# A change to a kernel

A Trainium2 kernel in raw Bass. Each change is traced through the code before it is run; then its result is given, and at the end why.

## The inputs

From the reference program:

~~~python
D_MODEL = 1024
BATCH = 1
SEQ = 256
DEPTH = 2
CTX_LEN = 256
GRID_W = 64
HEAD_DIM = 64
A_Q_HEADS = 6
A_KV_HEADS = 2
F_GROUPS = 4
F_GROUP_CH = 64
C_Q_HEADS = 6
C_KV_HEADS = 2
WINDOW = 128
Q_BLOCK = 128
ROPE_THETA = 10000.0
AXIS_ROT = HEAD_DIM // 2
D_FF = -(-8 * D_MODEL // (3 * 256)) * 256
NORM_EPS = 1e-6
NEG_INF = -1e30
Q_A_W = A_Q_HEADS * HEAD_DIM
KV_A_W = A_KV_HEADS * HEAD_DIM
F_W = F_GROUPS * F_GROUP_CH
Q_C_W = C_Q_HEADS * HEAD_DIM
KV_C_W = C_KV_HEADS * HEAD_DIM
IN_WIDTH = Q_A_W + 2 * KV_A_W + F_W + Q_C_W + 2 * KV_C_W
MIX_WIDTH = Q_A_W + F_W + Q_C_W
NEG_INF_2 = -1e30
FORCE_SCORE = 1e6
DA_HEADS = 4
DA_HEAD_DIM = 64
DA_V_DIM = 2 * DA_HEAD_DIM
SSM_HEADS = 8
SSM_HEAD_DIM = 64
SSM_D_INNER = SSM_HEADS * SSM_HEAD_DIM
SSM_GROUPS = 2
SSM_STATE = 128
SSM_CONV = 4
SSM_CHUNK = 256
SSM_CONV_CH = SSM_D_INNER + 2 * SSM_GROUPS * SSM_STATE
NSA_HEADS = 8
NSA_KV_GROUPS = 2
NSA_HEAD_DIM = 64
NSA_CMP_BLOCK = 32
NSA_CMP_STRIDE = 16
NSA_SEL_BLOCK = 64
def setup_inputs(seed=0):
    out = dict(first_inputs(seed))
    for name, value in second_inputs(seed + 1).items():
        if name != "x":
            out[name + "_2"] = value
    return out
def setup_inputs(seed=0):
    import zlib
    import numpy as np
    out = dict(_drawn_inputs(seed))
    spreads = {}
    factors = {'g_mix': 2.932,
     'q_norm': 2.96,
     'k_norm': 3.81,
     'sink': 64.0,
     'nsa_q_gain_2': 4.528,
     'nsa_k_gain_2': 5.41,
     'mla_cq_gain_2': 3.252,
     'mla_qn_gain_2': 3.255,
     'mla_qr_gain_2': 3.277,
     'mla_kn_gain_2': 3.705,
     'mla_kr_gain_2': 4.889}
    for name, (base, spread) in spreads.items():
        noise = np.random.default_rng([zlib.crc32(name.encode()), seed]).standard_normal(out[name].shape)
        drawn = base * np.exp(spread * noise) if base else spread * noise
        out[name] = jnp.asarray(drawn.astype(out[name].dtype))
    for name, factor in factors.items():
        out[name] = (out[name] * factor).astype(out[name].dtype)
    return out
~~~

## The kernel

This version passes the check below. Parts that the changes do not touch are left out, as marked.

~~~python
import math
import numpy as np
import concourse.bass as bass
from concourse import mybir
F32 = mybir.dt.float32
F32R = mybir.dt.float32r
U32 = mybir.dt.uint32
ALU = mybir.AluOpType
ACT = mybir.ActivationFunctionType
AX_X = mybir.AxisListType.X
P = 128
T = 256
NT = T // P
D = 1024
KT = D // P
HD = 64
# ... lines 17 to 20 left out
NEG = -1e30
# ... lines 22 to 24 left out
PC = 256
A_COLS = 1536
# ... lines 27 to 30 left out
def pack(fields):
    at, where = 0, {}
# ... lines 33 to 38 left out
ROWS1, N_ROWS1 = pack([("q_norm", 2 * HD), ("k_norm", 2 * HD), ("sink", 12), ("g_final", D)])
# ... lines 40 to 43 left out
CON1, N_CON1 = pack([("window", NT * 2 * T), ("dft_seq", NT * 2 * T), ("dft_cos", P), ("dft_sin", P),
# ... lines 45 to 49 left out
class Signal:
    def __init__(self, nc, name):
        self.sem, self.base = nc.alloc_semaphore(name), 0
    def __call__(self, n):
        return self.sem, self.base + n
    def passed(self, n):
        self.base += n
class Chain:
    def __init__(self, eng, steps):
        self.eng, self.steps = eng, steps
    def __call__(self, ins):
        ins.then_inc(self.steps.sem, 1)
        self.steps.passed(1)
        self.eng.wait_ge(*self.steps(0))
class Stream:
    def __init__(self, src, n, width):
        self.src, self.n, self.width = src, n, width
class Program:
    def __init__(self, nc, ap):
        self.nc, self.ap = nc, ap
        def sb(name, *shape):
            return nc.alloc_sbuf_tensor(name, [P, *shape], F32)
# ... lines 72 to 75 left out
        self.proj = sb("proj", NT, 2056)
        self.projc = sb("projc", NT, A_COLS)
        self.big = sb("big", 24 * T)
# ... lines 79 to 86 left out
        self.work = sb("work", 3072)
# ... lines 88 to 90 left out
        self.con = sb("con", N_CON)
        self.xn = self.big[:, 4096:6144].rearrange("p (t d) -> p t d", t=NT)
        self.mod_rows = nc.dram_tensor("mod_rows", (2, 6 * D), F32, kind="Internal").ap()
        self.ident = sb("ident", P)
        self.mod = sb("mod", 4 * KT, 2)
        self.scl = sb("scl", 2, 2, KT)
        self.small = sb("small", 256)
        self.neg_half = sb("neg_half", 4 * SSM_H)
        self.slot = sb("slot", NT, 2 * NE + 2)
# ... lines 100 to 108 stand in the diff
        self.w_lo = [Signal(nc, f"w_lo{i}") for i in range(3)]
        self.w_used = [Signal(nc, f"w_used{i}") for i in range(3)]
        self.names = {}
        self.meansq, self.rstd, self.roots = Signal(nc, "meansq_ready"), Signal(nc, "rstd_ready"), 0
        self.streams, self.stream_at = [], 0
        self.used = 0
        self.preloaded = 0
    def sig(self, name):
        if name not in self.names:
            self.names[name] = Signal(self.nc, name)
        return self.names[name]
    def con_at(self, where, name, *shape):
        a, b = where[name]
        v = self.con[:, a:b]
        return v if not shape else v.rearrange("p (a b) -> p a b", a=shape[0])
    def row(self, where, name, i=0, n=None):
        a, b = where[name]
        n = n or b - a
        return self.rows[:, a + i * n:a + i * n + n]
# ... lines 128 to 130 left out
    def load_chunk(self, sp, stream, c, g, turn=0, wait=True):
# ... lines 132 to 134 left out
        src = self.ap[stream.src]
        src = src[c] if isinstance(c, int) else src[bass.ds(c, 1)].rearrange("o p f -> (o p) f")
# ... lines 137 to 161 left out
    def wait_chunk(self, pe, g, turn=0):
        pe.wait_ge(self.slot_loaded[g % RING].sem, 16 * turn + 16 * (g // RING + 1))
def load_small(p, jobs):
    done = p.sig("small_loaded")
    with p.nc.Block(no_gpsimd_drain=True) as block:
        @block.scalar
        def _(act):
            for dst, src in jobs:
                act.dma_start(dst, src).then_inc(done.sem, 16)
            act.wait_ge(*done(16 * len(jobs)))
        @block.vector
        def _(dve):
            chain = Chain(dve, p.sig("dve_chain"))
            chain(dve.memset(p.neg_half[:], -0.5))
    done.passed(16 * len(jobs))
def start_loads(p, act, loads):
    for dst, src in loads:
        act.dma_start(dst, src).then_inc(p.sig("small_loaded").sem, 16)
# ... lines 180 to 186 left out
def adaln(p, l, loads):
# ... lines 188 to 193 left out
    turned, rows_out = p.sig("ada_turned"), p.sig("mod_rows_out")
# ... lines 195 to 200 left out
    with nc.Block(no_gpsimd_drain=True) as block:
        @block.sync
        def _(sp):
            p.load_stream(sp)
        @block.scalar
        def _(act):
            act.dma_start(mrow, p.ap["b_ada"][l:l + 1, :].broadcast_to([2, 6 * D])).then_inc(bias_in.sem, 16)
            act.activation(p.small[:, 16:32], p.col("c", 0, 16), ACT.Exp, scale=-1.0).then_inc(silu_e.sem, 1)
            act.wait_ge(*sc_kept(1))
            act.activation(scH, scT, ACT.Copy).then_inc(sc_hi.sem, 1)
            for q in range(2 * n):
# ... lines 212 to 218 left out
                act.activation(p.wH[:, b, :], p.ring[:, g % RING, (q % 2) * PIECE:(q % 2 + 1) * PIECE],
                               ACT.Copy).then_inc(p.w_hi[b].sem, 1)
# ... lines 221 to 225 left out
        def _(pe):
# ... lines 227 to 243 left out
            mm.then_inc(turned.sem, 1)
# ... lines 245 to 298 left out
def rstd_of(p, chain, dve, src, n, junk, out):
    heads = src.shape[1]
# ... lines 301 to 305 left out
def norm_rows(p, chain, eng, src, gains, junk, on_pool=False):
    parts, tiles, heads, n = src.shape
    first = 224 if on_pool else 0
    st = p.small[:, first:first + tiles * heads]
# ... lines 310 to 328 left out
def rope_rows(chain, eng, src, cos, sin, tmp):
    parts, tiles, heads, n = src.shape
# ... lines 331 to 338 left out
def heads_of(proj, a, n, d=HD):
    return proj[:, :, a:a + n * d].rearrange("p t (h d) -> p t h d", h=n)
def head_norm(p, chain, dve, src, gain, junk, stat):
    parts, heads, n = src.shape
    st = stat[:, 0:heads]
# ... lines 344 to 346 left out
def rope(chain, dve, src, cos, sin, tmp):
    parts, heads, n = src.shape
# ... lines 349 to 357 left out
def norm_src(p, src, scale, bias=None, loads=()):
    nc = p.nc
    xn, h = p.xn, p.work[:, 0:KT * T].rearrange("p (k t) -> p k t", k=KT)
    normed, turned, kept, hi, lo = (p.sig("x_normed"), p.sig("x_turned"), p.sig("h_kept"), p.sig("src_hi_ready"),
                                    p.sig("src_ready"))
    with nc.Block(no_gpsimd_drain=True) as block:
        @block.vector
        def _(dve):
            chain = Chain(dve, p.sig("dve_chain"))
            st = p.small[:, 0:NT]
# ... lines 368 to 385 left out
        def _(pool):
            rsqrts(p, pool, [NT])
        @block.scalar
        def _(act):
            act.activation(p.work[:, D:2 * D], src[:, 1, :], ACT.Square,
                           accum_out=p.small[:, 1:2]).then_inc(p.sig("square_sum").sem, 1)
            start_loads(p, act, loads)
            act.wait_ge(*p.rstd(0))
            act.activation(xn[:, 1, :], src[:, 1, :], ACT.Identity, scale=p.small[:, 1:2]).then_inc(normed.sem, 1)
            for k in range(KT):
                act.wait_ge(*kept(k + 1))
                act.activation(p.srcH[:, k, :], h[:, k, :], ACT.Copy).then_inc(hi.sem, 1)
            end_loads(p, act, loads)
        @block.tensor
        def _(pe):
            pe.wait_ge(*normed(NT))
            for k in range(KT):
                for t in range(NT):
                    mm = pe.transpose(p.ps[k][:, t * P:t * P + P], xn[:, t, k * P:k * P + P], p.ident[:, :])
                mm.then_inc(turned.sem, 1)
# ... lines 406 to 409 left out
def turn(p, groups):
    turned, kept_v, kept_a = p.sig("group_turned"), p.sig("group_kept_dve"), p.sig("group_kept_act")
    n = len(groups)
    with p.nc.Block(no_gpsimd_drain=True) as block:
        @block.tensor
        def _(pe):
            for j, (sources, _) in enumerate(groups):
                if j >= 4:
                    pe.wait_ge(*(kept_a if j % 2 else kept_v)((j - 4) // 2 + 1))
                for i, s in enumerate(sources):
                    parts, w = s.shape
                    mm = pe.transpose(p.ps[j % 4][0:w, i * P:i * P + parts], s, p.ident[0:parts, 0:parts])
                mm.then_inc(turned.sem, 1)
        @block.vector
        def _(dve):
            for j in range(0, n, 2):
                sources, dst = groups[j]
                dve.wait_ge(*turned(j + 1))
                dve.tensor_copy(dst, p.ps[j % 4][0:sources[0].shape[1], 0:dst.shape[1]]).then_inc(kept_v.sem, 1)
        @block.scalar
        def _(act):
            for j in range(1, n, 2):
                sources, dst = groups[j]
                act.wait_ge(*turned(j + 1))
                act.activation(dst, p.ps[j % 4][0:sources[0].shape[1], 0:dst.shape[1]],
                               ACT.Copy).then_inc(kept_a.sem, 1)
    turned.passed(n)
    kept_v.passed((n + 1) // 2)
    kept_a.passed(n // 2)
# ... lines 439 to 443 left out
        mm = pe.matmul(out, al, bh, start=False, stop=stop and i == n - 1, skip_group_check=True)
# ... lines 445 to 457 left out
    with p.nc.Block(no_gpsimd_drain=True) as block:
        @block.scalar
        def _(act):
            act.activation(p.sideH[:], p.side[:], ACT.Copy).then_inc(hi.sem, 1)
        @block.vector
        def _(dve):
            chain = Chain(dve, p.sig("dve_chain"))
            dve.wait_ge(*hi(1))
            chain(dve.tensor_tensor(p.sideL[:], p.side[:], p.sideH[:].bitcast(F32), ALU.subtract))
# ... lines 467 to 470 left out
        mm = products(pe, p.ps[0][:, m * NE:m * NE + NE],
                      [((p.srcH[:, k, ms], p.srcL[:, k, ms]), (p.sideH[:, k, :], p.sideL[:, k, :]))
                       for k in range(KT)], True, True)
    return mm
def linear(p, src, n_tok, n_feat=0, out=None, out_feat=None, residual=None, gate=None, side=None,
           out_at=None, loads=(), beside=None):
# ... lines 477 to 483 left out
    with nc.Block(no_gpsimd_drain=True) as block:
        @block.sync
        def _(sp):
            p.load_stream(sp)
        if beside is not None:
            @block.gpsimd
            def _(pool):
                beside(pool, taken)
# ... lines 492 to 587 left out
def ffn(p, residual, gate=None, loads=()):
# ... lines 589 to 606 left out
    def at(signal, turn, k):
# ... lines 608 to 610 left out
    with nc.Block(no_gpsimd_drain=True) as block:
        @block.sync
        def _(sp):
            p.load_stream(sp)
        @block.scalar
        def _(act):
# ... lines 617 to 619 left out
            def step(c, turn):
# ... lines 621 to 623 left out
                if c:
# ... lines 625 to 627 left out
                    act.activation(ex[:, (c - 1) % 2, :], p.ps[4 + (c - 1) % 2][:, 0:T], ACT.Exp,
                                   scale=-1.0).then_inc(exp_ready.sem, 1)
# ... lines 630 to 711 left out
def attention(p, items):
    n = len(items)
    scores, negmax, probs = p.sig("scores_ready"), p.sig("negmax_ready"), p.sig("probs_ready")
    masked, sunk = p.sig("probs_masked"), p.sig("sink_ready")
    pt_ready, pt_kept, pv, done = p.sig("pt_ready"), p.sig("pt_kept"), p.sig("pv_ready"), p.sig("attn_out")
    S = p.work[:, 0:1024].rearrange("p (b n) -> p b n", b=2)
    E = p.work[:, 1024:2048].rearrange("p (b n) -> p b n", b=2)
    PT = p.work[:, 2048:3072].rearrange("p (b n) -> p b n", b=2)
    has_valid = any(it.get("valid") is not None for it in items)
    def sinks(n):
        return sum(it.get("sink") is not None for it in items[:n])
# ... lines 723 to 726 left out
    with p.nc.Block(no_gpsimd_drain=True) as block:
        @block.tensor
        def _(pe):
            for i in range(n + 2):
                if i < n:
                    if i >= 2:
                        pe.wait_ge(*probs(i - 1))
                    qk = items[i]["qk"]
# ... lines 735 to 737 left out
                if 1 <= i <= n:
                    j = i - 1
                    pe.wait_ge(*(masked if has_valid else probs)(j + 1))
                    if j >= 2:
                        pe.wait_ge(*pt_kept(j - 1))
# ... lines 743 to 745 left out
                    mm.then_inc(pt_ready.sem, 1)
                if i >= 2:
                    j = i - 2
                    pe.wait_ge(*pt_kept(j + 1))
                    if j >= 2:
                        pe.wait_ge(*done(j - 1))
# ... lines 752 to 755 left out
                    mm.then_inc(pv.sem, 1)
        @block.vector
        def _(dve):
            chain = Chain(dve, p.sig("dve_chain"))
            for i in range(n + 2):
                if i < n:
                    it, st = items[i], p.stat[:, i % 4, :]
                    dve.wait_ge(*scores(i + 1))
                    s = p.ps[i % 2][:, 0:nk(i)]
                    if it.get("mask") is not None:
                        if i >= 2:
                            dve.wait_ge(*probs(i - 1))
                        chain(dve.tensor_tensor(S[:, i % 2, 0:nk(i)], s, it["mask"], ALU.add))
                        s = S[:, i % 2, 0:nk(i)]
                    chain(dve.tensor_reduce(st[:, 0:1], s, AX_X, ALU.max))
                    if it.get("sink") is not None:
                        chain(dve.tensor_scalar(st[:, 0:1], st[:, 0:1], it["scale"], it["sink"], ALU.mult, ALU.max))
                        dve.tensor_scalar(st[:, 1:2], st[:, 0:1], -1.0, None, ALU.mult).then_inc(negmax.sem, 1)
                    else:
                        dve.tensor_scalar(st[:, 1:2], st[:, 0:1], -it["scale"], None, ALU.mult).then_inc(negmax.sem, 1)
                    if has_valid:
                        dve.wait_ge(*probs(i + 1))
                        e = E[:, i % 2, 0:nk(i)]
                        dve.tensor_tensor(e, e, it["valid"], ALU.mult).then_inc(masked.sem, 1)
                if i >= 2:
                    it, st = items[i - 2], p.stat[:, (i - 2) % 4, :]
                    dve.wait_ge(*pv(i - 1))
                    if it.get("sink") is not None:
                        dve.wait_ge(*sunk(sinks(i - 1)))
                        chain(dve.tensor_tensor(st[:, 2:3], st[:, 2:3], st[:, 3:4], ALU.add))
                    chain(dve.reciprocal(st[:, 0:1], st[:, 2:3]))
                    dve.tensor_scalar(it["out"], p.ps[4 + i % 2][:, 0:it["out"].shape[1]], st[:, 0:1], None,
                                      ALU.mult).then_inc(done.sem, 1)
        @block.scalar
        def _(act):
            for i in range(n + 1):
                if i < n:
                    it, st = items[i], p.stat[:, i % 4, :]
                    act.wait_ge(*negmax(i + 1))
                    if it.get("sink") is not None:
                        act.activation(st[:, 3:4], it["sink"], ACT.Exp, bias=st[:, 1:2]).then_inc(sunk.sem, 1)
                    if i >= 2:
                        act.wait_ge(*pt_ready(i - 1))
                    s = p.ps[i % 2][:, 0:nk(i)] if it.get("mask") is None else S[:, i % 2, 0:nk(i)]
                    act.activation(E[:, i % 2, 0:nk(i)], s, ACT.Exp, bias=st[:, 1:2], scale=it["scale"],
                                   accum_out=st[:, 2:3]).then_inc(probs.sem, 1)
                if i >= 1:
                    j = i - 1
                    act.wait_ge(*pt_ready(j + 1))
                    if j >= 2:
                        act.wait_ge(*pv(j - 1))
                    w = blocks(j)
                    act.activation(PT[0:w[0], j % 2, 0:len(w) * P], p.ps[2 + j % 2][0:w[0], 0:len(w) * P],
                                   ACT.Copy).then_inc(pt_kept.sem, 1)
# ... lines 810 to 814 left out
def heads_to_T(src, first, count, dst, d=HD):
    groups = []
    for h in range(0, count, 2):
        hs = range(h, min(h + 2, count))
        groups.append(([src[:, t, first + a * d:first + a * d + d] for a in hs for t in range(NT)],
                       dst(h, len(hs))))
    return groups
# ... lines 822 to 825 left out
        chain, junk = pool_chain(p, pool), p.work[:, 1024:3072]
# ... lines 827 to 832 left out
def ctx_heads1(p, proj, l, queries):
    gains = [(0, 6, p.row(ROWS1, "q_norm", l, HD)), (6, 2, p.row(ROWS1, "k_norm", l, HD))]
    src = heads_of(proj, 0, 8) if queries else heads_of(proj, 6 * HD, 2)
    with p.nc.Block(no_gpsimd_drain=True) as block:
        @block.gpsimd
        def _(pool):
            rsqrts(p, pool, [16 if queries else 4])
        @block.vector
        def _(dve):
            norm_rows(p, Chain(dve, p.sig("dve_chain")), dve, src,
                      gains if queries else [(0, 2, gains[1][2])], p.work[:])
def fourier(p, proj):
# ... lines 845 to 848 left out
    with p.nc.Block(no_gpsimd_drain=True) as block:
# ... lines 850 to 862 left out
        def _(dve):
            for c in range(2):
                dve.wait_ge(*seq_done(c + 1))
                dve.tensor_copy(A[:, c, :], p.ps[c][:, :]).then_inc(seq_kept.sem, 1)
            for c in range(2):
                dve.wait_ge(*out_done(c + 1))
                dve.tensor_copy(p.oT[:, 3 + c, :], p.ps[2 + c][:, 0:T]).then_inc(out_kept.sem, 1)
    for s in (seq_done, seq_kept, out_done, out_kept):
        s.passed(2)
def o_groups(p, cuts):
    out = []
    for i in range(0, len(cuts), 2):
        two = cuts[i:i + 2]
        assert len(two) == 1 or two[1][0] == two[0][0] + 1
        out.append(([f(t) for _, f in two for t in range(NT)],
# ... lines 878 to 914 stand in the diff
    turn(p, o_groups(p, [(0, cut(0)), (1, cut(P))]) + o_groups(p, [(2, cut(2 * P))])
         + o_groups(p, [(5, cut(896)), (6, cut(896 + P))]) + o_groups(p, [(7, cut(896 + 2 * P))]))
    linear(p, p.oT, 4, residual=residual, gate=gate, loads=loads)
def block1(p, first_loads, last_loads):
    x, ctx = p.x, p.ctx
    px = p.proj[:, :, 0:A_COLS]
    pc = p.projc[:]
    for l in range(2):
        adaln(p, l, first_loads if l == 0 else ())
        norm_src(p, x, p.scl[:, 0, 0, :], p.mod[:, 0:8, 0])
        linear(p, None, 6, out=px, loads=[gate_load(p, 0, 0), gate_load(p, 1, 0)])
        norm_src(p, ctx, p.scl[:, 0, 1, :], p.mod[:, 0:8, 1])
        if l == 0:
            linear(p, None, 6, out=pc, beside=x_heads1(p, px, l))
# ... lines 929 to 936 stand in the diff
        norm_src(p, x, p.scl[:, 1, 0, :], p.mod[:, 16:24, 0])
        ffn(p, x, p.gates[:, 1, :], loads=[gate_load(p, 0, 1)] if l == 0 else last_loads)
        if l == 0:
            block1_attention(p, pc, l, False)
            fourier(p, pc)
            block1_mix_out(p, pc, ctx, p.gates[:, 0, :], loads=[gate_load(p, 1, 1)])
            norm_src(p, ctx, p.scl[:, 1, 1, :], p.mod[:, 16:24, 1])
            ffn(p, ctx, p.gates[:, 1, :])
    with p.nc.Block(no_gpsimd_drain=True) as block:
        @block.gpsimd
        def _(pool):
            rsqrts(p, pool, [NT])
        @block.vector
        def _(dve):
            norm_rows(p, Chain(dve, p.sig("dve_chain")), dve, x[:].unsqueeze(2),
                      [(0, 1, p.row(ROWS1, "g_final"))], p.work[:])
# ... lines 953 to 956 left out
def silu_by_parts(p, jobs):
    e = p.sig("silu_exp")
    with p.nc.Block(no_gpsimd_drain=True) as block:
        @block.scalar
        def _(act):
            for v, s in jobs:
                act.activation(s, v, ACT.Exp, scale=-1.0).then_inc(e.sem, 1)
        @block.vector
        def _(dve):
            chain = Chain(dve, p.sig("dve_chain"))
            for i, (v, s) in enumerate(jobs):
                dve.wait_ge(*e(i + 1))
                silu_rest(chain, dve, v, s)
# ... lines 970 to 972 left out
        chain, junk = pool_chain(p, pool), p.work[:, 1024:3072]
# ... lines 974 to 979 left out
def diff_attention(p):
    proj = p.proj
# ... lines 982 to 984 left out
    with p.nc.Block(no_gpsimd_drain=True) as block:
        @block.vector
        def _(dve):
            chain = Chain(dve, p.sig("dve_chain"))
            lr = p.row(ROWS2, "da_lam").rearrange("p (a b d) -> p a b d", a=2, b=2)
            prod = p.work[:, 0:128].rearrange("p (a d) -> p a d", a=2)
            chain(dve.tensor_tensor(prod, lr[:, :, 0, :], lr[:, :, 1, :], ALU.mult))
            dve.tensor_reduce(p.small[:, 36:38], prod, AX_X, ALU.add).then_inc(dots_ready.sem, 1)
            dve.wait_ge(*dots_ready(1))
            dve.wait_ge(*exp_ready(1))
            chain(dve.tensor_tensor(lam, p.small[:, 38:39], p.small[:, 39:40], ALU.subtract))
            chain(dve.tensor_scalar(lam, lam, LAM_INIT, None, ALU.add))
        @block.scalar
        def _(act):
            act.wait_ge(*dots_ready(1))
            act.activation(p.small[:, 38:40], p.small[:, 36:38], ACT.Exp).then_inc(exp_ready.sem, 1)
    exp_ready.passed(1)
    dots_ready.passed(1)
    qT = p.big[:, 0:8 * T].rearrange("p (h n) -> p h n", h=8)
    kT = p.big[:, 12 * T:20 * T].rearrange("p (h n) -> p h n", h=8)
# ... lines 1005 to 1007 left out
    items = []
    for h in range(4):
        for c in range(2):
            for t in range(NT):
                n = (t + 1) * P
                items.append(dict(qk=[(qT[0:HD, 2 * h + c, t * P:t * P + P], kT[0:HD, 2 * h + c, 0:n])],
                                  v=[proj[:, b, 1024 + h * P:1024 + h * P + P] for b in range(t + 1)],
                                  mask=p.con_at(CON2, "causal", NT)[:, t, 0:n], scale=HD ** -0.5,
                                  out=proj[:, t, (2 * h + c) * P:(2 * h + c) * P + P]))
    attention(p, items)
    with p.nc.Block(no_gpsimd_drain=True) as block:
        @block.gpsimd
        def _(pool):
            rsqrts(p, pool, [4 * NT])
        @block.vector
        def _(dve):
            chain = Chain(dve, p.sig("dve_chain"))
            w = p.work[:, 1024:2048].rearrange("p (t c) -> p t c", t=NT)
            for t in range(NT):
                o = proj[:, t, 0:1024].rearrange("p (h c d) -> p h c d", h=4, c=2)
                wt = w[:, t, :].rearrange("p (h d) -> p h d", h=4)
                chain(dve.tensor_scalar(wt, o[:, :, 1, :], lam, None, ALU.mult))
                chain(dve.tensor_tensor(wt, o[:, :, 0, :], wt, ALU.subtract))
            norm_rows(p, chain, dve, heads_of(w, 0, 4, P), [(0, 4, p.row(ROWS2, "subln"))], p.work[:])
            chain(dve.tensor_scalar(proj[:, :, 0:512], w, 1.0 - LAM_INIT, None, ALU.mult))
def mamba(p):
# ... lines 1034 to 1042 left out
    def convolve(eng, chain, tiles, on_pool=False):
# ... lines 1044 to 1055 left out
    with nc.Block(no_gpsimd_drain=True) as block:
        @block.vector
        def _(dve):
            chain = Chain(dve, p.sig("dve_chain"))
            bias = p.row(ROWS2, "dt_bias").unsqueeze(1).broadcast_to([P, NT, 8])
# ... lines 1061 to 1079 left out
        def _(pool):
            convolve(pool, pool_chain(p, pool), range(6, KT), True)
        @block.scalar
        def _(act):
            act.wait_ge(*dt_u(1))
            act.activation(ex, u, ACT.Exp).then_inc(dt_e.sem, 1)
            act.activation(neg_a[:, 0, :], p.row(ROWS2, "a_log"), ACT.Exp).then_inc(dt_e.sem, 1)
# ... lines 1087 to 1098 left out
    mask = p.con_at(CON2, "tri_mask", NT)
    wide, sums, ncs_ready = p.sig("ad_wide"), p.sig("ssm_sums"), p.sig("ncs_ready")
    shifted, decayed, mt_ready, y_ready = (p.sig("decay_in"), p.sig("decay_out"), p.sig("mt_ready"), p.sig("ssm_y"))
    with nc.Block(no_gpsimd_drain=True) as block:
# ... lines 1103 to 1169 left out
        def _(act):
# ... lines 1171 to 1173 left out
            for i in range(16):
# ... lines 1175 to 1178 left out
                act.activation(MT[:, h % 2, s, :], dec[:, s, :], ACT.Exp,
                               bias=ncs[:, s, h:h + 1]).then_inc(decayed.sem, 1)
# ... lines 1181 to 1183 left out
    with nc.Block(no_gpsimd_drain=True) as block:
        @block.gpsimd
        def _(pool):
            rsqrts(p, pool, [2 * NT])
        @block.vector
        def _(dve):
            chain = Chain(dve, p.sig("dve_chain"))
            chain(dve.tensor_tensor(y, y, p.proj[:, :, 1536:2048], ALU.mult))
            norm_rows(p, chain, dve, heads_of(y, 0, 2, 256), [], p.work[:])
            chain(dve.tensor_tensor(y, y, p.gates[:, 0:1, 0:512].broadcast_to([P, NT, 512]), ALU.mult))
# ... lines 1194 to 1217 left out
    with nc.Block(no_gpsimd_drain=True) as block:
        @block.gpsimd
        def _(pool):
            rsqrts(p, pool, [2], parts=N_CMP)
# ... lines 1222 to 1265 left out
        def _(act):
            for kind in range(2):
                act.wait_ge(*hid(kind + 1))
                act.activation(hsb[:, 0, :], p.ps[0][0:HD, 0:2 * N_CMP], ACT.Exp, scale=-1.0).then_inc(act_exp.sem, 1)
# ... lines 1270 to 1276 left out
        chain, junk = pool_chain(p, pool), p.work[:, 1024:3072]
        for a, n, gain, chunks in ((0, 8, p.row(ROWS2, "nsa_q"), 2), (768, 2, p.row(ROWS2, "nsa_k", 1, HD), 4),
                                   (1024, 2, p.row(ROWS2, "nsa_k", 2, HD), 5)):
# ... lines 1280 to 1285 left out
    proj = p.proj
    ck, ckT = nsa_compress(p, w1, w2)
    qT = p.big[:, 0:8 * T].rearrange("p (h n) -> p h n", h=8)
    kT = p.big[:, 3072:3072 + 4 * T].rearrange("p (h n) -> p h n", h=4)
# ... lines 1290 to 1294 left out
    items = []
# ... lines 1296 to 1303 left out
    items = []
# ... lines 1305 to 1316 left out
    with p.nc.Block(no_gpsimd_drain=True) as block:
        @block.scalar
        def _(act):
            act.activation(gx, proj[:, :, 1280:1304], ACT.Exp, scale=-1.0).then_inc(gate_exp.sem, 1)
# ... lines 1321 to 1336 left out
    proj = p.proj
    q = p.gates[:].rearrange("p a d -> p (a d)")[:, 0:1536].rearrange("p (t c) -> p t c", t=NT)
    flat = p.projc[:].rearrange("p t c -> p (t c)")
    kv = flat[:, 0:2048].rearrange("p (t c) -> p t c", t=NT)
    o = flat[:, 2048:3072].rearrange("p (t c) -> p t c", t=NT)
    big = p.big
    cT = big[:, 5120:5888].rearrange("p (k t) -> p k t", k=3)
    with nc.Block(no_gpsimd_drain=True) as block:
        @block.gpsimd
        def _(pool):
            rsqrts(p, pool, [NT, NT, NT])
        @block.vector
        def _(dve):
            chain = Chain(dve, p.sig("dve_chain"))
            for a, n, name in ((1304, 256, "cq"), (1560, 128, "ckv"), (1688, 64, "kr")):
                norm_rows(p, chain, dve, heads_of(proj, a, 1, n), [(0, 1, p.row(ROWS2, name))], p.work[:])
            rope_rows(chain, dve, heads_of(proj, 1688, 1), p.con_at(CON2, "rope_c", NT), p.con_at(CON2, "rope_s", NT),
                      p.work[:])
    turn(p, [([proj[:, t, 1304 + k * P:1304 + k * P + P] for t in range(NT)], cT[:, k, :]) for k in range(3)])
    up, kept = p.sig("mla_up"), p.sig("mla_kept")
    jobs = []
# ... lines 1358 to 1363 left out
    with nc.Block(no_gpsimd_drain=True) as block:
        @block.gpsimd
        def _(pool):
            rsqrts(p, pool, [4 * NT, 4 * NT, 4 * NT])
        @block.tensor
        def _(pe):
            for j, (dst, pairs) in enumerate(jobs):
                for i, (a, b) in enumerate(pairs):
                    mm = pe.matmul(p.ps[j][:, 0:dst.shape[1]], a, b, start=i == 0, stop=i == len(pairs) - 1)
                mm.then_inc(up.sem, 1)
# ... lines 1374 to 1396 left out
    items = []
# ... lines 1398 to 1407 left out
def route(p):
# ... lines 1409 to 1418 left out
    with nc.Block(no_gpsimd_drain=True) as block:
# ... lines 1420 to 1432 left out
        def _(act):
            for t in range(NT):
                act.wait_ge(*diff(t + 1))
                act.activation(p.small[:, 49:50], p.small[:, 48:49], ACT.Exp).then_inc(ex.sem, 1)
        @block.vector
        def _(dve):
# ... lines 1439 to 1443 left out
            for t in range(NT):
# ... lines 1445 to 1448 left out
                first, second = p.small[:, 52:60], p.small[:, 80:88]
# ... lines 1450 to 1473 left out
def moe(p, gain):
# ... lines 1475 to 1479 left out
    big = p.big
# ... lines 1481 to 1496 left out
    def at(signal, i, per_pair, turn, per_turn, n):
        return signal.sem, i * per_pair + turn * per_turn + (signal.base + n)
    def chunks(eng, b, step):
        step(0, b * FC)
        step(0, b * FC + 1)
        with eng.Fori(0, inner) as turn:
            for r in range(RING):
                step(turn, b * FC + 2 + r)
        step(0, b * FC + FC)
    def piece(k, kind):
        return p.ring[:, (g0 + k) % RING, kind * PIECE:(kind + 1) * PIECE]
    with nc.Block(no_gpsimd_drain=True) as block:
        @block.sync
        def _(sp):
            pairs = sp.value_load(p.trip[0:1, 0:1], min_val=4, max_val=8)
            with sp.Fori(1, pairs * pair_rounds) as rnd:
                for r in range(RING):
                    g = g0 + r
                    sp.wait_ge(p.slot_free.sem, rnd * RING + (g - RING + 1))
                    chunk = (rnd % (4 * pair_rounds)) * RING + r
                    sp.dma_start(p.ring[:, g % RING, :],
                                 p.ap["moe"][bass.ds(chunk, 1)].rearrange("o p f -> (o p) f")
                                 ).then_inc(p.slot_loaded[g % RING].sem, 16)
# ... lines 1520 to 1579 left out
        def _(act):
# ... lines 1581 to 1585 left out
            with act.Fori(0, pairs) as i:
                for b in range(2):
                    def step(turn, k):
                        def at_chunk(signal, n):
                            return at(signal, i, 2 * FC, turn, RING, n)
                        if k > b * FC:
                            act.wait_ge(*at_chunk(gu_ready, k))
                            act.wait_ge(*at_chunk(a_ready, k - 2))
                            act.activation(ex[:, (k - 1) % 2, :], p.ps[2 + (k - 1) % 2][:, 0:P], ACT.Exp,
                                           scale=-1.0).then_inc(exp_ready.sem, 1)
# ... lines 1596 to 1605 left out
        def _(dve):
# ... lines 1607 to 1616 left out
            def keep_gathered(i, j):
                for part in range(2):
                    dve.wait_ge(*at(gathered, i, 4, 0, 0, 2 * j + part + 1))
# ... lines 1620 to 1626 left out
            with dve.Fori(0, pairs) as i:
                for b in range(2):
                    make_pick(i, b + 1)
                    def step(turn, k):
                        def at_chunk(signal, n):
                            return at(signal, i, 2 * FC, turn, RING, n)
                        def done(n):
                            return at(dve_step, i, 4 * FC, turn, 2 * RING, 2 * (k - 1) + n)
                        if k > b * FC:
                            a = (k - 1) % 2
                            e, r, bank = ex[:, a, :], rc[:, a, :], p.ps[2 + a]
                            dve.wait_ge(*at_chunk(exp_ready, k))
                            dve.tensor_scalar(e, e, 1.0, None, ALU.add).then_inc(dve_step.sem, 1)
                            dve.wait_ge(*done(1))
                            dve.reciprocal(r, e).then_inc(dve_step.sem, 1)
                            dve.wait_ge(*done(2))
                            dve.tensor_tensor(r, r, bank[:, 0:P], ALU.mult).then_inc(half_ready.sem, 1)
                            dve.wait_ge(*at_chunk(half_ready, k))
                            dve.tensor_tensor(aJ[:, a, :], r, bank[:, P:2 * P], ALU.mult).then_inc(a_ready.sem, 1)
                            dve.wait_ge(*at_chunk(act_hi, k))
                            dve.wait_ge(*at_chunk(a_ready, k))
                            dve.tensor_tensor(p.actL[:, 0:P], aJ[:, a, :], p.actH[:, 0:P].bitcast(F32),
                                              ALU.subtract).then_inc(act_ready.sem, 1)
                            dve.wait_ge(*at_chunk(p.w_hi[DOWN], k))
                            dve.tensor_tensor(p.wL[:, DOWN, :], piece(k - 1, DOWN), p.wH[:, DOWN, :].bitcast(F32),
                                              ALU.subtract).then_inc(p.w_lo[DOWN].sem, 1)
# ... lines 1653 to 1656 left out
                    for q in range(4):
                        t, hf = q // 2, q % 2
                        x = p.x[:, t, hf * 512:hf * 512 + 512]
                        dve.wait_ge(*at(scattered, i, 8, 0, 0, 4 * b + q + 1))
# ... lines 1661 to 1681 left out
def build(nc, ap, dbg=None, upto=None):
# ... lines 1683 to 1703 left out
    with nc.Block(no_gpsimd_drain=True) as block:
        @block.sync
        def _(sp):
            sp.dma_start(ap["out"].rearrange("(t p) d -> p t d", p=P), p.x[:]).then_inc(stored.sem, 16)
            sp.wait_ge(*stored(16))
    return p
def constants():
# ... lines 1711 to 1713 left out
    window = np.concatenate([np.zeros((T, T)), np.where(np.abs(q[None] - q[:, None]) <= 128, 0.0, NEG)], 1)
# ... lines 1715 to 1724 left out
    row, colp = (q // 64).astype(f), (q % 64).astype(f)
# ... lines 1726 to 1738 left out
def kernel(**inputs):
# ... lines 1740 to 1742 left out
    arrays = {}
    def feature_columns(v):
        return v.reshape(-1, P).T
    def chunks(w, width):
        n = -(-w.shape[1] // width)
        if n * width != w.shape[1]:
            w = np.concatenate([w, np.zeros((w.shape[0], n * width - w.shape[1]), w.dtype)], 1)
        return np.ascontiguousarray(w.reshape(KT, P, n, width).transpose(2, 1, 0, 3).reshape(n, P, KT * width))
    def ffn_chunks(gate, up, down):
        n = gate.shape[-1] // P
        out = np.empty((n, P, 3, KT * P), gate.dtype)
        for i, w in enumerate((gate, up)):
            out[:, :, i].reshape(n, P, KT, P)[:] = w.reshape(KT, P, n, P).transpose(2, 1, 0, 3)
        out[:, :, 2] = down.reshape(n, P, D)
        return out.reshape(n, P, SLOT)
# ... lines 1758 to 1767 stand in the diff
    arrays["ev_in"] = chunks(ev[:, 0:3072], PC)
    arrays["w_dt"] = np.ascontiguousarray(ev[:, 3072:3080].reshape(KT, P, 8).transpose(1, 0, 2))
    arrays["ev_out"] = chunks(a["ev_w_out_2"][0], PC)
    arrays["ffn_ev"] = ffn_chunks(a["ffn_w_gate_2"][0], a["ffn_w_up_2"][0], a["ffn_w_down_2"][0])
    arrays["od_in"] = chunks(a["od_w_in_2"][0], PC)
    arrays["od_out"] = chunks(a["od_w_out_2"][0], PC)
    arrays["moe"] = np.concatenate([ffn_chunks(a["moe_w_gate_2"][0, e], a["moe_w_up_2"][0, e], a["moe_w_down_2"][0, e])
                                    for e in range(NE)])
    arrays["router"] = np.ascontiguousarray(a["moe_router_2"][0].reshape(KT, P, NE).transpose(1, 0, 2))
    arrays["cmp_w1"] = np.ascontiguousarray(a["nsa_cmp_w1_2"][0].reshape(2, 32, HD, HD).transpose(2, 0, 1, 3))
    arrays["cmp_w2"] = np.ascontiguousarray(a["nsa_cmp_w2_2"][0].transpose(1, 0, 2))
    arrays["w_uq"] = np.ascontiguousarray(a["mla_w_uq_2"][0].reshape(2, P, 768).transpose(1, 0, 2))
    arrays["w_ukv"] = a["mla_w_ukv_2"][0]
    pos = a["nsa_cmp_pos_2"][0].transpose(2, 0, 1).reshape(HD, 64)
    arrays["cols"] = np.concatenate([
        feature_columns(a["g_mix"]), feature_columns(a["g_ffn"]), feature_columns(a["ev_norm_mix_2"][0]),
        feature_columns(a["ev_norm_ffn_2"][0]), feature_columns(a["od_norm_mix_2"][0]),
        feature_columns(a["od_norm_ffn_2"][0]),
# ... lines 1786 to 1792 stand in the diff
        "mla_kn_gain", "mla_kr_gain")])[None]
    arrays["ssm_norm"] = a["ssm_norm_gain_2"].reshape(1, 512)
    arrays["con1"], arrays["con2"] = constants()
    arrays["ident"] = np.eye(P, dtype=np.float32)
    nc = bacc.Bacc("TRN2", target_bir_lowering=False, num_devices=1)
    ap, maps = {}, {}
    for name, v in arrays.items():
        v = np.ascontiguousarray(v)
# ... lines 1801 to 1806 left out
~~~

## The check

Each version is built for the chip and then run in the instruction-level simulator with its race detector on. The run must end, and the outputs must be finite and agree with the reference within bounds. A version can fail by a data race, a semaphore race, a deadlock, NaN or inf, wrong values, a read of memory that it has not written, or a refusal by the build. The simulator fills memory that was never written with NaN and refuses most reads of bytes that still belong to an earlier tile.

## Change 1, to the kernel above

~~~diff
--- before.py
+++ after.py
@@ -100,9 +100,12 @@
         self.weight = sb("weight", NT, 2 * NE + 2)
         self.stat = sb("stat", 4, 4)
         self.side = sb("side", KT, NE)
+        self.att = sb("att", 4, 8)
+        self.neg_sink = sb("neg_sink", 12)
         self.trip = nc.alloc_sbuf_tensor("trip", [P, 1], mybir.dt.int32)
         self.idx = nc.alloc_sbuf_tensor("idx", [P, 8], U32)
-        self.ps = [nc.alloc_psum_tensor(f"bank{i}", [P, 512], F32) for i in range(8)]
+        self.psum = nc.alloc_psum_tensor("bank", [P, 8, 512], F32)
+        self.ps = [self.psum[:, i, :] for i in range(8)]
         self.slot_loaded = [Signal(nc, f"slot_loaded{i}") for i in range(RING)]
         self.slot_free = Signal(nc, "slot_free")
         self.w_hi = [Signal(nc, f"w_hi{i}") for i in range(3)]
@@ -878,37 +881,184 @@
                     p.oT[:, two[0][0]:two[0][0] + len(two), :].rearrange("p k t -> p (k t)")))
     return out
 def block1_attention(p, proj, l, x_tokens):
-    kT = p.big[:, 0:8 * T].rearrange("p (h n) -> p h n", h=4)
-    qT = p.big[:, 8 * T:20 * T].rearrange("p (h n) -> p h n", h=12)
-    def q_dst(first):
-        return lambda h, m: qT[0:HD, first + h:first + h + m, :].rearrange("p h t -> p (h t)")
-    turn(p, heads_to_T(proj, 0, 6, q_dst(0)) + heads_to_T(proj, 896, 6, q_dst(6)))
-    items = []
-    for h in range(12):
-        for t in range(NT):
-            kv, window = h // 3, h >= 6
-            v_at = 512 + 64 * kv if kv < 2 else 1408 + 64 * (kv - 2)
-            q_at = h * HD if not window else 896 + (h - 6) * HD
-            v = [p.projc[:, b, v_at:v_at + HD] for b in range(NT)]
-            if x_tokens:
-                v += [p.proj[:, b, v_at:v_at + HD] for b in range(NT)]
-            it = dict(qk=[(qT[0:HD, h, t * P:t * P + P], kT[0:HD, kv, 0:len(v) * P])], v=v, scale=HD ** -0.5,
-                      out=proj[:, t, q_at:q_at + HD])
-            if window:
-                it["sink"] = p.row(ROWS1, "sink")[:, l * 6 + h - 6:l * 6 + h - 5]
-                if x_tokens:
-                    it["mask"] = p.con_at(CON1, "window", NT)[:, t, :]
-            items.append(it)
-    attention(p, items[:12])
-    attention(p, items[12:])
-def block1_keys(p, proj, at):
-    kT = p.big[:, 0:8 * T].rearrange("p (h n) -> p h n", h=4)
-    groups = []
-    for g, first in enumerate((384, 1280)):
-        for h in range(2):
-            groups.append(([proj[:, t, first + h * HD:first + h * HD + HD] for t in range(NT)],
-                           kT[0:HD, 2 * g + h, at:at + T]))
-    turn(p, groups)
+    nb = 4 if x_tokens else 2
+    n = nb * P
+    units = [(m, t) for m in range(6) for t in range(NT)]
+    nu = len(units)
+    kT = p.big[:, 0:4 * T].rearrange("p (g n) -> p g n", g=2)
+    qT = p.big[:, 8 * T:14 * T].rearrange("p (m n) -> p m n", m=6)
+    v1 = p.big[:, 4608:4608 + 16 * 65].rearrange("p (b k d) -> p b k d", b=4, k=4)
+    E = p.work[:, 0:2048].rearrange("p (b h n) -> p b h n", b=2, h=2)
+    PT = [v.rearrange("p (h n) -> p h n", h=2) for v in (p.work[:, 2048:3072], p.big[:, 3584:4608])]
+    scale = HD ** -0.5
+    jobs = [(0, "k", 0), (1, "q", 0), (0, "q", 1), (2, "q", 2), (3, "k", 1), (4, "q", 3), (6, "q", 4), (8, "q", 5)]
+    jobs = [j for j in jobs if x_tokens or j[1] == "q"]
+    early = 2 if x_tokens else 1
+    jobs_in = [[j for j in range(early, len(jobs)) if jobs[j][0] == u] for u in range(nu)]
+    jobs_for = [1 + max(j for j in range(len(jobs)) if jobs[j][2] <= (m // 3 if jobs[j][1] == "k" else m))
+                for m in range(6)]
+    scores, negmax, probs, sunk = p.sig("pair_scores"), p.sig("pair_negmax"), p.sig("pair_probs"), p.sig("pair_sunk")
+    pt_ready, pt_kept, pv, done = p.sig("pair_pt_ready"), p.sig("pair_pt_kept"), p.sig("pair_pv"), p.sig("pair_out")
+    turned, turn_kept, v_kept = p.sig("pair_turned"), p.sig("pair_turn_kept"), p.sig("pair_v_kept")
+    def token_rows(b):
+        return (p.projc, b) if b < NT else (p.proj, b - NT)
+    def q_at(m):
+        return 2 * m * HD if m < 3 else 896 + (2 * m - 6) * HD
+    def kv_of(m, h):
+        return 2 * (m // 3) + h
+    def sink_of(u):
+        m = units[u][0]
+        return None if m < 3 else slice(l * 6 + 2 * m - 6, l * 6 + 2 * m - 4)
+    def sinks(u):
+        return sum(sink_of(i) is not None for i in range(u))
+    def stat(u):
+        return p.att[:, u % 4, :]
+    def pv_out(u):
+        return p.ps[6 + u % 2][:, 0:130].rearrange("p (h d) -> p h d", h=2)
+    with p.nc.Block(no_gpsimd_drain=True) as block:
+        @block.gpsimd
+        def _(pool):
+            for b in range(nb):
+                src, t = token_rows(b)
+                for g, a in enumerate((512, 1408)):
+                    pool.tensor_copy(v1[:, b, 2 * g:2 * g + 2, 0:HD],
+                                     src[:, t, a:a + 2 * HD].rearrange("p (k d) -> p k d", k=2)
+                                     ).then_inc(v_kept.sem, 1)
+            pool.memset(v1[:, 0:nb, :, HD:HD + 1], 1.0).then_inc(v_kept.sem, 1)
+        @block.tensor
+        def _(pe):
+            def turn_job(j):
+                u, kind, i = jobs[j]
+                bank = p.ps[6 + u % 2]
+                if j >= early:
+                    pe.wait_ge(*turn_kept(j))
+                if u >= 4:
+                    pe.wait_ge(*done(u - 3))
+                if kind == "q":
+                    for t in range(NT):
+                        mm = pe.transpose(bank[:, t * P:t * P + P], proj[:, t, q_at(i):q_at(i) + P], p.ident[:, :])
+                else:
+                    at = 384 if i == 0 else 1280
+                    for b in range(nb):
+                        src, t = token_rows(b)
+                        mm = pe.transpose(bank[:, b * P:b * P + P], src[:, t, at:at + P], p.ident[:, :])
+                mm.then_inc(turned.sem, 1)
+            def score(u):
+                m, t = units[u]
+                pe.wait_ge(*turn_kept(jobs_for[m]))
+                if u >= 2:
+                    pe.wait_ge(*probs(2 * (u - 1)))
+                for c in range(0, n, T):
+                    for h in range(2):
+                        r = slice(h * HD, h * HD + HD)
+                        mm = pe.matmul(p.ps[2 * (u % 2) + h][:, c:c + T], qT[r, m, t * P:t * P + P],
+                                       kT[r, m // 3, c:c + T], start=True, stop=True)
+                mm.then_inc(scores.sem, 1)
+            def turn_probs(u):
+                for h in range(2):
+                    pe.wait_ge(*probs(2 * u + h + 1))
+                    if u:
+                        pe.wait_ge(*pt_kept(2 * u + h - 1))
+                    for b in range(nb):
+                        mm = pe.transpose(p.ps[4 + h][:, b * P:b * P + P], E[:, u % 2, h, b * P:b * P + P], p.ident[:, :])
+                    mm.then_inc(pt_ready.sem, 1)
+            def values(u):
+                m, t = units[u]
+                if u == 0:
+                    pe.wait_ge(*v_kept(2 * nb + 1))
+                if u >= 2:
+                    pe.wait_ge(*done(u - 1))
+                if u + 2 < nu and jobs_in[u + 2]:
+                    pe.wait_ge(*turn_kept(jobs_in[u + 2][-1] + 1))
+                for h in range(2):
+                    pe.wait_ge(*pt_kept(2 * u + h + 1))
+                    for b in range(nb):
+                        mm = pe.matmul(pv_out(u)[:, h, :], PT[u % 2][:, h, b * P:b * P + P], v1[:, b, kv_of(m, h), :],
+                                       start=b == 0, stop=b == nb - 1)
+                mm.then_inc(pv.sem, 1)
+            for j in range(early):
+                turn_job(j)
+            for u in range(nu + 2):
+                if u < nu:
+                    score(u)
+                    for j in jobs_in[u]:
+                        turn_job(j)
+                if 1 <= u <= nu:
+                    turn_probs(u - 1)
+                if u >= 2:
+                    values(u - 2)
+        @block.scalar
+        def _(act):
+            def keep_turned(j):
+                u, kind, i = jobs[j]
+                act.wait_ge(*turned(j + 1))
+                dst = qT[:, i, :] if kind == "q" else kT[:, i, 0:n]
+                act.activation(dst, p.ps[6 + u % 2][:, 0:dst.shape[1]], ACT.Copy).then_inc(turn_kept.sem, 1)
+            def keep_probs(u):
+                if u >= 2:
+                    act.wait_ge(*pv(u - 1))
+                for h in range(2):
+                    act.wait_ge(*pt_ready(2 * u + h + 1))
+                    act.activation(PT[u % 2][:, h, 0:n], p.ps[4 + h][:, 0:n], ACT.Copy).then_inc(pt_kept.sem, 1)
+            def exps(u):
+                st = stat(u)
+                act.wait_ge(*negmax(u + 1))
+                for h in range(2):
+                    act.activation(E[:, u % 2, h, 0:n], p.ps[2 * (u % 2) + h][:, 0:n], ACT.Exp, bias=st[:, 2 + h:3 + h],
+                                   scale=scale).then_inc(probs.sem, 1)
+                if sink_of(u) is not None:
+                    act.activation(st[:, 4:6], st[:, 4:6], ACT.Exp).then_inc(sunk.sem, 1)
+            for j in range(early):
+                keep_turned(j)
+            for u in range(nu + 1):
+                if u < nu:
+                    for j in jobs_in[u]:
+                        keep_turned(j)
+                if u >= 1:
+                    keep_probs(u - 1)
+                if u < nu:
+                    exps(u)
+        @block.vector
+        def _(dve):
+            chain = Chain(dve, p.sig("dve_chain"))
+            chain(dve.tensor_scalar(p.neg_sink[:, :], p.row(ROWS1, "sink"), -1.0, None, ALU.mult))
+            def maxima(u):
+                m, t = units[u]
+                st = stat(u)
+                dve.wait_ge(*scores(u + 1))
+                s = p.psum[:, 2 * (u % 2):2 * (u % 2) + 2, 0:n]
+                if m >= 3 and x_tokens:
+                    a = T + (P if t == 0 else 0)
+                    edge = p.con_at(CON1, "window", NT)[:, t, a:a + P].unsqueeze(1).broadcast_to([P, 2, P])
+                    chain(dve.tensor_tensor(s[:, :, a:a + P], s[:, :, a:a + P], edge, ALU.add))
+                chain(dve.tensor_reduce(st[:, 0:2], s, AX_X, ALU.max))
+                if sink_of(u) is None:
+                    dve.tensor_scalar(st[:, 2:4], st[:, 0:2], -scale, None, ALU.mult).then_inc(negmax.sem, 1)
+                else:
+                    ns = p.neg_sink[:, sink_of(u)]
+                    chain(dve.scalar_tensor_tensor(out=st[:, 2:4], in0=st[:, 0:2], scalar=-scale, in1=ns,
+                                                   op0=ALU.mult, op1=ALU.min))
+                    dve.tensor_tensor(st[:, 4:6], st[:, 2:4], ns, ALU.subtract).then_inc(negmax.sem, 1)
+            def keep(u):
+                m, t = units[u]
+                st, o = stat(u), pv_out(u)
+                dve.wait_ge(*pv(u + 1))
+                if sink_of(u) is None:
+                    chain(dve.reciprocal(st[:, 6:8].unsqueeze(2), o[:, :, HD:HD + 1]))
+                else:
+                    dve.wait_ge(*sunk(sinks(u + 1)))
+                    chain(dve.tensor_tensor(st[:, 0:2].unsqueeze(2), o[:, :, HD:HD + 1], st[:, 4:6].unsqueeze(2), ALU.add))
+                    chain(dve.reciprocal(st[:, 6:8], st[:, 0:2]))
+                dve.tensor_tensor(proj[:, t, q_at(m):q_at(m) + P].rearrange("p (h d) -> p h d", h=2), o[:, :, 0:HD],
+                                  st[:, 6:8].unsqueeze(2).broadcast_to([P, 2, HD]), ALU.mult).then_inc(done.sem, 1)
+            for u in range(nu + 2):
+                if u < nu:
+                    maxima(u)
+                if u >= 2:
+                    keep(u - 2)
+    for s, k in ((scores, nu), (negmax, nu), (probs, 2 * nu), (sunk, sinks(nu)), (pt_ready, 2 * nu), (pt_kept, 2 * nu),
+                 (pv, nu), (done, nu), (turned, len(jobs)), (turn_kept, len(jobs)), (v_kept, 2 * nb + 1)):
+        s.passed(k)
 def block1_mix_out(p, proj, residual, gate, loads=()):
     def cut(a):
         return lambda t: proj[:, t, a:a + P]
@@ -929,8 +1079,6 @@
         else:
             linear(p, None, 3, out=pc, out_at=[256, 512, 1280], beside=x_heads1(p, px, l))
         ctx_heads1(p, pc, l, l == 0)
-        block1_keys(p, pc, 0)
-        block1_keys(p, px, T)
         block1_attention(p, px, l, True)
         fourier(p, px)
         block1_mix_out(p, px, x, p.gates[:, 0, :])
@@ -1758,10 +1906,15 @@
     arrays["x"] = a["x"].reshape(T, D)
     arrays["b_ada"] = a["b_ada"]
     arrays["ctx"] = a["ctx"].reshape(T, D)
+    order = [0, 3, 1, 4, 2, 5]
+    heads = np.concatenate([np.arange(h * HD, h * HD + HD) for h in order])
+    in_cols, out_rows = np.arange(1536), np.arange(1024)
+    in_cols[0:384], in_cols[896:1280] = heads, 896 + heads
+    out_rows[0:384], out_rows[640:1024] = heads, 640 + heads
     for l in range(2):
         arrays[f"w_ada{l}"] = chunks(a["w_ada"][l], PC)
-        arrays[f"w_in{l}"] = chunks(a["w_in"][l], PC)
-        arrays[f"w_out{l}"] = chunks(a["w_out"][l], PC)
+        arrays[f"w_in{l}"] = chunks(a["w_in"][l][:, in_cols], PC)
+        arrays[f"w_out{l}"] = chunks(a["w_out"][l][out_rows], PC)
         arrays[f"ffn{l}"] = ffn_chunks(a["w_gate"][l], a["w_up"][l], a["w_down"][l])
     arrays["w_in1_kv"] = arrays["w_in1"][[1, 2, 5]]
     ev = a["ev_w_in_2"][0]
@@ -1786,7 +1939,9 @@
         np.stack([a["c"][0].reshape(KT, P), a["c_ctx"].reshape(KT, P)], -1).transpose(1, 0, 2).reshape(P, 16),
         a["ssm_conv_w_2"][0].reshape(4, KT, P).transpose(2, 1, 0).reshape(P, 32),
         feature_columns(a["ssm_conv_b_2"][0]), np.concatenate([pos, np.zeros_like(pos)], 0)], 1)
-    arrays["rows1"] = np.concatenate([a[k].reshape(-1) for k in ("q_norm", "k_norm", "sink", "g_final")])[None]
+    rows1 = {k: a[k] for k in ("q_norm", "k_norm", "sink", "g_final")}
+    rows1["sink"] = a["sink"][:, order]
+    arrays["rows1"] = np.concatenate([v.reshape(-1) for v in rows1.values()])[None]
     arrays["rows2"] = np.concatenate([a[k + "_2"].reshape(-1) for k in (
         "da_q_gain", "da_k_gain", "da_lambda", "da_subln_gain", "ssm_dt_bias", "ssm_a_log", "ssm_d",
         "nsa_q_gain", "nsa_k_gain", "mla_cq_gain", "mla_ckv_gain", "mla_qn_gain", "mla_qr_gain",
~~~

### Trace

1. Hunks in order.
 - `__init__`: adds `att` [P,4,8] and `neg_sink` [P,12]; the eight bank tensors become one `psum` [P,8,512], with `p.ps[i]` a view of bank i.
 - `block1_attention`: rewritten as one block over 12 units (pair m, tile t). It uses banks 0-3 (scores), 4-5 (turned probabilities), 6-7 (turns and PV), eleven `pair_*` signals, `work` 0:3072 and `big` 0:5648.
 - `block1`: drops both `block1_keys` calls.
 - Host: permutes `w_in` columns, `w_out` rows and sinks by `order = [0, 3, 1, 4, 2, 5]`.

2. Space. `att` is 128 bytes per partition and `neg_sink` 48. The whole SBUF total cannot be formed, and this growth is small. PSUM stays 8 × 2 KiB = 16 KiB. Each `p.ps[i]` view starts on a bank boundary, so matmul outputs stay within one bank: 512 columns at most, 130 for PV.

3. Is the head permutation consistent? Pair m=0 holds heads 0 and 3, whose kv heads were 0//3=0 and 3//3=1. `kv_of(m, h)` gives 0 and 1. Pair 3 holds window heads 0 and 3, giving kv 2 and 3. The kv columns 384:512 turn into partitions 0:64 and 64:128, and `r = slice(h * HD, h * HD + HD)` selects the same rows in `qT` and `kT`. `out_rows` permutes 0:384 and 640:1024, the two attention parts around the 256 Fourier rows. The sink slice for m=3, l=0 is 0:2 of `a["sink"][:, order]`, heads 0 and 3. `w_in1_kv` takes chunks 1, 2 and 5, whose k and v columns are unpermuted; its q columns are unused for l=1. The printed q gain in `ctx_heads1` is the same for every head; the body of `x_heads1` is left out. The layouts agree.

4. Regions of `big`: `kT` 0:1024, `qT` 2048:3584, `PT[1]` 3584:4608, `v1` 4608:5648, within 6144. None overlap. `E` is `work` 0:2048 and `PT[0]` 2048:3072.

5. Who writes `kT` in the context pass, which has no "k" jobs? The x pass fills `kT[:, i, 0:512]` with context first. The context pass reads `big` 0:256 and 512:768. The old layout also needed these ranges after the Fourier and FFN steps (heads 0 and 1 at stride 512), though only on partitions 0:64. The new code needs partitions 64:128 too. Printed users between are `xn` at 4096:6144; other scratch lines are left out. A column range kept for half the partitions yet overwritten on the other half is possible only in unseen lines.

6. Turn jobs, x pass. `early`=2: job 0 (k0, bank 6) and job 1 (q0, bank 7). `jobs_in`: 0→[2], 2→[3], 3→[4], 4→[5], 6→[6], 8→[7]. `jobs_for` is 2, 3, 4, 6, 7, 8. Unit 6 (m=3) waits `turn_kept(6)`: job 5 was turned at unit 4, so it is met. Job 7 at unit 8 serves unit 10. Context pass: six q jobs, `early`=1, `jobs_for` 1 to 6; unit 6 waits 4, and job 3 ran at unit 4. Every wait names an earlier job.

7. Banks 6 and 7: can ACT read a turn while PE writes PV there? At PE trip 4, job 5 uses bank 6 after `done(1)`, unit 0's evacuation. `values(2)` then writes bank 6, after `turn_kept(6)` from `jobs_in[4]` = [5]. At trip 2, job 3 reuses bank 6 after `turn_kept(3)`, and `values(0)` waits `turn_kept(4)`. At trip 3, job 4 fills bank 7 and `values(1)` waits `turn_kept(5)`. Unit 11 has no job; it waits `done(10)`, unit 9 on bank 7. In the context pass bank 7 holds only early job 0, kept before `score(0)`. The Trainium skill's PSUM page makes any two engines in one bank and quadrant a collision; these waits separate every pair.

8. Score banks. `score(u)` waits `probs(2 * (u - 1))`, both exps of unit u-2, which themselves follow `negmax` and so the DVE reads of that unit. The two row tiles, partitions 0 and 64, go to banks 2(u%2) and 2(u%2)+1, so different row tiles never share a bank. The increment sits on the last matmul, and the Trainium skill's TensorE page says matmuls complete in program order. The second `start=True` into the bank at column 256 clears bits, not data, and nothing accumulates there.

9. Banks 4 and 5. `turn_probs(u)` waits `pt_kept(2u+h-1)`: for u=1, h=0 that is 1, the copy from bank 4. ACT waits `pt_ready(2u+h+1)`. `E[u%2]` is rewritten by `exps(u)` only after `keep_probs(u-1)`, which waits on turns of u-1, later than u-2's. `PT[u%2]` is rewritten after `pv(u-1)`, unit u-2.

10. PV groups: head 0 finishes its nb matmuls before head 1's `start` clears the bank's bits, so no open sum is lost. Column 64 multiplies ones, giving the denominator. `v_kept` reaches 4·2+1=9 in the x pass and 5 in context, matching `v_kept(2 * nb + 1)`. Pool reads v columns of SBUF, while DVE writes only q columns. Pool touches no PSUM.

11. Cycle test, trip 6: PE `score(6)` needs `probs(10)` from ACT trip 4; job 6 needs `done(3)`, DVE `keep(2)` at DVE trip 4, needing `pv(3)` from PE trip 4. ACT trip 6 waits `turned(7)`, then `pt_ready(12)`, which needs ACT trip 5's exps and copies. `values(4)` needs `pt_kept(10)` from ACT trip 5 and `turn_kept(7)`, first in ACT trip 6. DVE `maxima(6)` precedes `keep(4)` and needs only `score(6)`. Last trip 13: `values(11)` needs `pt_kept(24)`, from ACT trip 12. No cycle.

12. Arithmetic. The reduce takes [P,2,n] to [P,2]. The new minimum gives min(-scale·max, -sink); `st[4:6]` is that minus `ns`, hence sink minus the shift. The mask is added only at 384:512 for t=0 and 256:384 for t=1; elsewhere among the x keys |q-k| is at most 127, so the mask is zero. Each two-input DVE instruction has at most one PSUM tensor, all starts are partition 0, and PSUM writes are fp32.

13. Statistics slots. Slot u%4 is rewritten at unit u. ACT's bias reads for u-4 precede `probs(2(u-1))`, and `sunk` for u-4 was awaited in `keep(u-4)`. `sinks(u + 1)` is 1 at unit 6 and 6 at unit 11, one increment per window unit. Chained waits separate dependent DVE operations, and `neg_sink` is chained before its first use. The `passed` counts match: 12, 24, 6, and 8 or 6 jobs.

14. Two build matters stay open: the total semaphore count after eleven more, and acceptance of a DVE pattern spanning two banks. The Trainium skill says one instruction may read several PSUM banks on trn2. The riskiest access is the shared use of banks 6 and 7, closed by `pe.wait_ge(*turn_kept(jobs_in[u + 2][-1] + 1))` with `done(u - 3)`. No fault was found, so the forecast is a pass.

Verdict before the run: it passes the check (chance of passing: 84 in 100).

### Result

The version passed the check. It also gave the right result on a Trainium2 chip.

## Why change 1 passed

A near version failed with a data race:

~~~text
PsumBankConflict: PSUM bank conflict (core 0): PE WRITE(bank) and the earlier DVE READ(bank) both use PSUM bank 6, partitions 0-31, and nothing orders them: the earlier instruction is DVE instruction #184 and engine PE is only synchronized with DVE instructions through #183.
Prior Instruction I-2902 : DVE Reciprocal wait:S[pair_pv]>=1 out=[dt.float32@att_set+6:[[32, 128], [1, 2]]] in=[dt.float32@bank_set+3136:[[4096, 128], [65, 2]]]  update:S[dve_chain]++1
[cut]
~~~

From that version to this one (the hunks that bear on the fault; 4 others are left out):

~~~diff
--- before.py
+++ after.py
@@ -914,6 +915,5 @@
         return p.att[:, u % 4, :]
     def pv_out(u):
-        a = (u % 2) * 130
-        return p.ps[6][:, a:a + 130].rearrange("p (h d) -> p h d", h=2)
+        return p.ps[6 + u % 2][:, 0:130].rearrange("p (h d) -> p h d", h=2)
     with p.nc.Block(no_gpsimd_drain=True) as block:
         @block.gpsimd
@@ -929,19 +929,22 @@
         def _(pe):
             def turn_job(j):
-                kind, i = jobs[j]
-                if j:
+                u, kind, i = jobs[j]
+                bank = p.ps[6 + u % 2]
+                if j >= early:
                     pe.wait_ge(*turn_kept(j))
+                if u >= 4:
+                    pe.wait_ge(*done(u - 3))
                 if kind == "q":
                     for t in range(NT):
-                        mm = pe.transpose(p.ps[7][:, t * P:t * P + P], proj[:, t, q_at(i):q_at(i) + P], p.ident[:, :])
+                        mm = pe.transpose(bank[:, t * P:t * P + P], proj[:, t, q_at(i):q_at(i) + P], p.ident[:, :])
                 else:
                     at = 384 if i == 0 else 1280
                     for b in range(nb):
                         src, t = token_rows(b)
-                        mm = pe.transpose(p.ps[7][:, b * P:b * P + P], src[:, t, at:at + P], p.ident[:, :])
+                        mm = pe.transpose(bank[:, b * P:b * P + P], src[:, t, at:at + P], p.ident[:, :])
                 mm.then_inc(turned.sem, 1)
             def score(u):
                 m, t = units[u]
-                pe.wait_ge(*turn_kept(first_job[m + 1]))
+                pe.wait_ge(*turn_kept(jobs_for[m]))
                 if u >= 2:
                     pe.wait_ge(*probs(2 * (u - 1)))
@@ -966,4 +969,6 @@
                 if u >= 2:
                     pe.wait_ge(*done(u - 1))
+                if u + 2 < nu and jobs_in[u + 2]:
+                    pe.wait_ge(*turn_kept(jobs_in[u + 2][-1] + 1))
                 for h in range(2):
                     pe.wait_ge(*pt_kept(2 * u + h + 1))
~~~

Both PV outputs of neighbouring units are in flight together: PE may run `values(1)` while DVE is still in `keep(0)`. The wait `done(u - 1)` is guarded by `if u >= 2`, so nothing holds `values(1)` back from unit 0's evacuation. What keeps it legal is `return p.ps[6 + u % 2][:, 0:130]...`: unit 1 writes bank 7 while DVE reads bank 6. From unit 2 on, `done(u - 1)` covers unit u-2, the last unit with its PV output in the same bank.

The near version put both units in `p.ps[6]`, at columns 0 and 130. Its message shows DVE's `Reciprocal`, waiting `pair_pv` >= 1, reading `bank_set+3136` = 6·512 + 64, which is unit 0's denominator column. The PE write is cut off the message, but in the printed lines only `pv_out` puts PE writes of this block in bank 6, and from unit 2 on `values` waits `done(u - 1)`, which leaves `values(1)`. Disjoint columns do not help: the rule, from the Trainium skill's PSUM page and matched by the message, goes by bank and 32-partition quadrant.

The turns, formerly alone in bank 7, now share banks 6 and 7. `done(u - 3)` in `turn_job` and `turn_kept(jobs_in[u + 2][-1] + 1)` in `values` order them; no run shows these two waits removed (not run).

The trace in hindsight. The forecast was right. Step 7 decided it, by following banks 6 and 7 through trips 2, 3 and 4 and unit 11. It asked chiefly about ACT's reads of turns, and never said that `values(1)` carries no `done` wait and is safe only because unit 1 has bank 7. Step 14 likewise named the turn waits rather than that alternation as the riskiest place.

Step 5 rested on left-out lines for what happens to `kT` between the passes, and step 3 on the unprinted body of `x_heads1`; the correct values leave neither as a fault in this check. The doubts in step 14, semaphore count and the two-bank DVE pattern, are settled by the build and by the chip run.

To carry over. When a kernel overlaps PE's output for one unit with DVE's evacuation of the previous one, check the first trips that a guard such as `if u >= 2` exempts, and count PSUM conflicts by bank and quadrant, not by columns.
